# A change to a kernel

A Trainium2 kernel in raw Bass. Each change is traced through the code before it is run; then its result is given, and at the end why.

## The inputs

From the reference program:

~~~python
D_MODEL = 1024
BATCH = 1
SEQ = 256
DEPTH = 1
CHUNK = 64
EPS = 1e-6
GLA_HEADS = 4
GLA_DK = 64
GLA_DV = 128
GLA_GATE_RANK = 16
GLA_GATE_TAU = 16.0
GLA_GATE_BIAS_INIT = 2.0
ATT_HEADS = 8
ATT_DH = 64
N_BACK_CHUNKS = 8
BAND_CHUNKS = N_BACK_CHUNKS + 1
REL_CLIP = 256
MASK_VALUE = -1e30
N_EXPERTS = 32
TOP_K = 4
D_FF = D_MODEL
SWIGLU_ALPHA = 1.702
SWIGLU_LIMIT = 7.0
MOE_BLOCK = 256
GLA_QK_W = GLA_HEADS * GLA_DK
GLA_V_W = GLA_HEADS * GLA_DV
ATT_W = ATT_HEADS * ATT_DH
MIX_W = GLA_V_W + ATT_W
IN_SIZES = (GLA_QK_W, GLA_QK_W, GLA_V_W, GLA_GATE_RANK, GLA_V_W, ATT_W, ATT_W, ATT_W)
IN_W = sum(IN_SIZES)
IN_SPLITS = [int(s) for s in np.cumsum(IN_SIZES)[:-1]]
kernel_name = "hybrid_gla_bandattn_moe_block"
_drawn_inputs = setup_inputs
def setup_inputs(seed: int = 0) -> dict:
    key = jax.random.key(seed)
    ks = jax.random.split(key, 17)
    f32 = jnp.float32
    L, D = DEPTH, D_MODEL
    nrm = lambda k, shape, s: jax.random.normal(k, shape, f32) * s
    return {
        "x": nrm(ks[0], (BATCH, SEQ, D), 1.0),
        "norm1_g": 1.0 + nrm(ks[1], (L, D), 0.02),
        "w_in": nrm(ks[2], (L, D, IN_W), D ** -0.5),
        "gla_gate_up": nrm(ks[3], (L, GLA_GATE_RANK, GLA_QK_W), GLA_GATE_RANK ** -0.5),
        "gla_gate_bias": GLA_GATE_BIAS_INIT + nrm(ks[4], (L, GLA_QK_W), 0.1),
        "gla_norm_g": 1.0 + nrm(ks[5], (L, GLA_DV), 0.02),
        "q_norm_g": 1.0 + nrm(ks[6], (L, ATT_DH), 0.02),
        "k_norm_g": 1.0 + nrm(ks[7], (L, ATT_DH), 0.02),
        "rel_bias": nrm(ks[8], (L, ATT_HEADS, 2 * REL_CLIP + 1), 0.3),
        "w_out": nrm(ks[9], (L, MIX_W, D), MIX_W ** -0.5),
        "norm2_g": 1.0 + nrm(ks[10], (L, D), 0.02),
        "router_w": nrm(ks[11], (L, D, N_EXPERTS), D ** -0.5),
        "router_b": nrm(ks[12], (L, N_EXPERTS), 0.01),
        "moe_w_in": nrm(ks[13], (L, N_EXPERTS, D, 2 * D_FF), D ** -0.5),
        "moe_b_in": nrm(ks[14], (L, N_EXPERTS, 2 * D_FF), 0.01),
        "moe_w_out": nrm(ks[15], (L, N_EXPERTS, D_FF, D), D_FF ** -0.5),
        "moe_b_out": nrm(ks[16], (L, N_EXPERTS, D), 0.01),
    }
def setup_inputs(seed=0):
    import zlib
    import numpy as np
    out = dict(_drawn_inputs(seed))
    spreads = {}
    factors = {'q_norm_g': 3.012,
     'k_norm_g': 8.0,
     'moe_b_in': 8.0,
     'moe_b_out': 8.0,
     'gla_norm_g': 2.912,
     'router_b': 2.815}
    for name, (base, spread) in spreads.items():
        noise = np.random.default_rng([zlib.crc32(name.encode()), seed]).standard_normal(out[name].shape)
        drawn = base * np.exp(spread * noise) if base else spread * noise
        out[name] = __import__('jax').numpy.asarray(drawn.astype(out[name].dtype))
    for name, factor in factors.items():
        out[name] = (out[name] * factor).astype(out[name].dtype)
    return out
~~~

## The kernel

This version passes the check below. Parts that the changes do not touch are left out, as marked.

~~~python
import math
from contextlib import ExitStack
import concourse.bass as bass
from concourse import mybir
P = 128
D = 1024
S = 256
T = S // P
CHUNK = 64
NCH = S // CHUNK
KD = D // P
EPS = 1e-6
# ... lines 13 to 16 left out
NE, TOPK, F = 32, 4, 1024
ALPHA, LIMIT = 1.702, 7.0
SIG_LIMIT = 1.0 / (1.0 + math.exp(-ALPHA * LIMIT))
GROUP = 512
UNITS = 4
# ... lines 22 to 24 left out
PLACE = {g: i for i, g in enumerate(ORDER)}
GROUP_COL = (1552, 2064, 2576, 0, 512, 1040)
LR_COL = 1024
SLOTS = 64
ROUNDS = S // SLOTS
PAIRS = 2
EPI = 2 * PAIRS
ITERS = NE // EPI
SPARE_F = 2048
ROWS_IN, ROWS_OUT = 2, 4
# ... lines 35 to 50 left out
AX = mybir.AxisListType.X
def build(nc, x, norm1_g, w_in, gla_gate_up, gla_gate_bias, gla_norm_g, q_norm_g, k_norm_g,
          rel_bias, w_out, norm2_g, router_w, router_b, moe_w_in, moe_b_in, moe_w_out,
          moe_b_out, out):
    with ExitStack() as ctx:
        def sb(name, shape, dt=F32):
            return ctx.enter_context(nc.sbuf_tensor(name, shape, dt))
# ... lines 58 to 61 left out
                mixes = mix_parts[:, :]
        with nc.sbuf_tensor("split_parts", [P, 5 * SPARE_F], F32R) as split_parts:
            parts = split_parts[:, :]
        ring = sb("ring", [P, RING, CHUNK_F])
        acc = sb("acc", [P, T, D])
        area = sb("area", [P, 15104])
        bias_parts = sb("bias_parts", [P, 3 * D], BF16)
        ident = sb("ident", [P, P])
        later = sb("later", [P, P])
        earlier = sb("earlier", [P, P], BF16)
        ones16 = sb("ones16", [P, P], BF16)
        four_idents = sb("four_idents", [P, NE])
# ... lines 74 to 80 stand in the diff
        gains = sb("gains", [P, 19 + KD])
        w_router = sb("w_router", [P, KD, NE])
        b_router = sb("b_router", [P, NE])
        stat = sb("stat", [P, 128])
        gates = sb("gates", [P, T, NE])
        mask = sb("mask", [P, T, NE], BF16)
# ... lines 87 to 93 stand in the diff
        def part(base, off, *dims):
            n = 1
            for d in dims:
                n *= d
            v = base[:, off:off + n]
            if len(dims) == 1:
                return v
            names = "abc"[:len(dims)]
            return v.rearrange("p (%s) -> p %s" % (" ".join(names), " ".join(names)),
                               **{c: d for c, d in zip(names, dims)})
        def split_part(off, *dims):
            return part(parts, off, *dims)
# ... lines 106 to 146 left out
        extra = [part(area, at, CHUNK_F) for at in (0, 9216)]
# ... lines 148 to 150 left out
        x1 = part(area, 4096, 2, T, GROUP)
        x1T = part(area, 7168, KD, S)
# ... lines 153 to 158 left out
        pick = [part(area, 13632 + 256 * i, T, P) for i in range(PAIRS)]
        pick_gated = [part(area, 6144 + 256 * i, T, P) for i in range(PAIRS)]
        bias_pick = [part(area, 14400 + 64 * i, 64).bitcast(BF16) for i in range(PAIRS)]
        onehot = part(area, 14528, T * TOPK, NE)
        gated_hot = part(area, 14784, T * TOPK, NE)
        route_tmp = part(area, 15040, T, NE)
        bank = [ctx.enter_context(nc.psum_tensor(f"bank{i}", [P, 512], F32)) for i in range(8)]
# ... lines 166 to 205 left out
        x1T_psum, x1T_act, x1T_dve, logit_psum, top_ready, top_expd = map(
            sem, ("x1T_psum", "x1T_act", "x1T_dve", "logit_psum", "top_ready", "top_expd"))
        mask_ready, rank_psum, count_psum, slots_ready, flags_ready = map(
            sem, ("mask_ready", "rank_psum", "count_psum", "slots_ready", "flags_ready"))
        gated_ready, bias_pick_ready = map(sem, ("gated_ready", "bias_pick_ready"))
        chunks_used, route_ready, pack_psum, pack_ready, hidden_psum = map(
            sem, ("chunks_used", "route_ready", "pack_psum", "pack_ready", "hidden_psum"))
# ... lines 213 to 225 left out
        def flag_column(quad, rnd):
            return (rnd - 1) * ITERS + quad
        def all_rounds(eng, run, last=None, more=None):
# ... lines 229 to 233 left out
            with eng.If(eng.value_load(flags[0:1, 24:25], min_val=0, max_val=1) != 0):
# ... lines 235 to 238 left out
                for rnd in range(1, ROUNDS):
                    with eng.Fori(0, ITERS) as quad:
                        col = eng.snap(quad + (rnd - 1) * ITERS)
                        flag = eng.value_load(flags[0:1, bass.ds(col, 1)], min_val=0, max_val=1)
                        with eng.If(flag != 0):
                            it = eng.snap(done, min_val=ITERS, max_val=ITERS * ROUNDS)
                            run(it, quad, rnd)
# ... lines 246 to 258 left out
        def _(sp):
# ... lines 260 to 265 left out
            def fill(buf, full, quad, c, piece=None):
                job, r = divmod(c, JOB_CHUNKS)
                if r < IN_CHUNKS:
                    k, e = divmod(r, 2)
                    rows = slice(k * ROWS_IN * P, (k + 1) * ROWS_IN * P)
                    src = moe_w_in[0, bass.ds(quad * EPI + 2 * job + e, 1), rows, :]
                    src = src.rearrange("a (p b) f -> p a (b f)", b=ROWS_IN)
                else:
                    k, e = divmod(r - IN_CHUNKS, 2)
                    rows = slice(k * ROWS_OUT * P, (k + 1) * ROWS_OUT * P)
                    src = moe_w_out[0, bass.ds(quad * EPI + 2 * job + e, 1), rows, :]
# ... lines 277 to 282 left out
            def fill_ring(slot, quad, c):
                fill(ring[:, slot, :], ring_full[slot], quad, c)
            def fill_piece(slot, quad, c, i):
                fill(ring[:, slot, :], ring_full[slot] if i == PIECES[c] - 1 else piece_full[c][i], quad, c, i)
# ... lines 287 to 307 left out
            sp.dma_start(b_router[:, :], bass.AP(router_b.tensor, router_b.offset, [[0, P], [1, NE]]))\
# ... lines 309 to 355 left out
            def run(it, quad, rnd):
                first = static(it, 0)
                for c in range(RING if first else 0, ITER_CHUNKS):
                    if first and FIRST_EXTRA + RING <= c < 2 * RING:
                        continue
                    if static(it, ITERS - 1) and c in PIECES:
                        if c % 2 == 0:
                            sp.wait_ge(chunks_used, it * ITER_CHUNKS + c - RING + 2)
                            for i in range(PIECES[c]):
                                fill_piece(c % RING, quad, c, i)
                                fill_piece((c + 1) % RING, quad, c + 1, i)
                        continue
                    sp.wait_ge(chunks_used, it * ITER_CHUNKS + c - RING + 1)
                    fill_ring(c % RING, quad, c)
# ... lines 370 to 384 left out
        def _(pool):
            steps = [0]
            def step(ins):
                steps[0] += 1
                ins.then_inc(pool_step, 1)
                pool.wait_ge(pool_step, steps[0])
            step(pool.memset(ident[:, :], 0.0))
            step(pool.memset(eps[:, :], EPS))
            pool.affine_select(out=ident[:, :], in_=ident[:, :], compare_op=ALU.not_equal, fill=1.0,
                               base=0, pattern=[[-1, P]], channel_multiplier=1).then_inc(ident_ready, 1)
            pool.wait_ge(ident_ready, 1)
            step(pool.memset(ones[:, :], 1.0))
            step(pool.memset(w_lr, 0.0))
            pool.memset(gate_up, 0.0).then_inc(pads_ready, 1)
            step(pool.memset(chunk_of[:, :], 0.0))
            step(pool.memset(state[:, :, :, :], 0.0))
            step(pool.memset(chunk_of[0:64, 0:1], 1.0))
            step(pool.memset(chunk_of[64:128, 1:2], 1.0))
            step(pool.affine_select(out=later[:, :], in_=ones[:, :], compare_op=ALU.is_gt, fill=0.0,
                                    base=0, pattern=[[-1, P]], channel_multiplier=1))
            step(pool.affine_select(out=area[:, o:o + P], in_=ones[:, :], compare_op=ALU.is_gt, fill=0.0,
                                    base=0, pattern=[[1, P]], channel_multiplier=-1))
            step(pool.tensor_copy(earlier[:, :], area[:, o:o + P]))
            step(pool.tensor_copy(ones16[:, :], ones[:, :]))
# ... lines 409 to 415 stand in the diff
            step(pool.iota(pair_first[:, :], [[2, NE // 2]], base=0, channel_multiplier=0,
                           allow_small_or_imprecise_dtypes=True))
            for i in range(3):
                step(pool.iota(expert_diff[32 * i:32 * i + 32, :], [[-1, 2], [0, 64]], base=0,
                               channel_multiplier=1, allow_small_or_imprecise_dtypes=True))
            step(pool.memset(expert_diff[96:128, :], -5.0))
            pool.memset(bias_parts[96:128, :], 0.0).then_inc(consts_ready, 1)
            pool.wait_ge(bias_in, 48)
            pool.tensor_scalar(bias_raw[32:64, :], bias_raw[32:64, :], 1.0, None, ALU.add).then_inc(bias_one, 1)
        @block.scalar
        def _(act):
            act.dma_start(params[0:8, :], norm1_g[0].rearrange("(k p) -> k p", p=P)).then_inc(g1_in, 16)
            units = [0]
            def high_parts(count):
                for n in range(units[0], units[0] + count):
                    at, i = divmod(n, UNITS)
                    g = ORDER[at]
                    act.wait_ge(w_in_full[g] if at else w_first_full[i], 16)
                    if n >= SPLITS:
                        act.wait_ge(units_used, n - SPLITS + 1)
                    act.activation(w_high[n % SPLITS], w_buf[g][:, 2 * i:2 * i + 2, :], ACT.Copy)\
                        .then_inc(w_high_ready, 1)
                units[0] += count
            def hT_high_part(n):
                half, t = divmod(n, 2)
                act.wait_ge(hT_written, n + 1)
                act.activation(hT_high[:, 4 * half:4 * half + 4, t * P:(t + 1) * P],
                               hT[:, 4 * half:4 * half + 4, t * P:(t + 1) * P], ACT.Copy)\
                    .then_inc(hT_high_ready, 1)
            def sum_of_squares(t):
                act.wait_ge(x_in[t], 16)
                act.activation(x_squares[:, t, :], acc[:, t, :], ACT.Square, accum_out=stat[:, t:t + 1])\
                    .then_inc(sq1, 1)
            def project_out(g):
                at = PLACE[g]
                act.wait_ge(units_used, UNITS * (at + 1))
                for t in range(T):
                    act.activation(proj[:, t, g * GROUP:(g + 1) * GROUP], bank[4 + 2 * (at % 2) + t][:, :],
                                   ACT.Copy, scale=stat[:, t:t + 1]).then_inc(proj_ready, 1)
# ... lines 455 to 461 left out
            def roots(g):
                act.wait_ge(qk_summed, 2 * g + 2)
                act.activation(stat[:, 32 + 16 * g:48 + 16 * g], stat[:, 64 + 16 * g:80 + 16 * g], ACT.Sqrt,
                               bias=eps[:, 0:1], scale=1.0 / ADH).then_inc(qk_root, 1)
            def turned(n):
# ... lines 467 to 469 left out
                act.activation(dst[:, 2 * (n % 2):2 * (n % 2) + 2, :],
                               bank[(2, 3, 0, 1)[n]][:, :].rearrange("p (a b) -> p a b", a=2), ACT.Copy,
                               scale=gains[:, gain:gain + 1]).then_inc(qkT_ready, 1)
            def exps(t, heads):
                act.wait_ge(max_ready, t + 1)
                for h in heads:
                    ins = act.activation(scores[t][:, h, :], scores[t][:, h, :], ACT.Exp,
                                         bias=stat[:, 8 + 8 * t + h:9 + 8 * t + h],
                                         accum_out=stat[:, 96 + 8 * t + h:97 + 8 * t + h])
                    if h == AH - 1:
                        ins.then_inc(exp_ready, 1)
            def probs_turned(n):
                act.wait_ge(probT_psum, n + 1)
                dst = probT[0][:, 4 * (n % 2):4 * (n % 2) + 4, P * (n // 2):P * (n // 2) + P]
                act.activation(dst, bank[4 + n % 2][:, :].rearrange("p (a b) -> p a b", a=4), ACT.Copy)\
                    .then_inc(probT_ready, 1)
            mix_units = [0]
            def mix_high_parts(count):
                for u in range(mix_units[0], mix_units[0] + count):
                    if u >= SPLITS:
                        act.wait_ge(mix_units_used, u - SPLITS + 1)
                    act.activation(mix_high[u % SPLITS], mix_weights(u), ACT.Copy).then_inc(mix_high_ready, 1)
                mix_units[0] += count
            def heads_mixed(n):
                act.wait_ge(att_psum, n + 1)
                act.activation(mixT_high[:, 4 + 2 * n:6 + 2 * n, :], bank[n][:, :].rearrange("p (a b) -> p a b", a=2),
                               ACT.Copy).then_inc(att_ready, 1)
# ... lines 497 to 507 left out
            act.activation(stat[:, 2:4], stat[:, 0:2], ACT.Sqrt, bias=eps[:, 0:1], scale=1.0 / D).then_inc(root1, 1)
# ... lines 509 to 513 left out
            act.activation(lrT, bank[0][:, 0:S], ACT.Copy).then_inc(lr_ready, 1)
# ... lines 515 to 524 left out
            act.activation(bias_staged[2][0:96, :], bias_raw[0:96, :], ACT.Copy).then_inc(bias_high, 1)
# ... lines 526 to 532 left out
            act.activation(bias_staged[1][0:96, :], bias_raw[0:96, :], ACT.Copy).then_inc(bias_mid, 1)
# ... lines 534 to 546 left out
            act.activation(gla_qT, bank[2][:, :].rearrange("p (a b) -> p a b", a=2), ACT.Copy,
# ... lines 548 to 552 left out
            act.activation(stat[:, 24:32], bank[5][:, 0:8], ACT.Exp, scale=1.0 / GTAU).then_inc(rev_exp, 1)
# ... lines 554 to 588 left out
            act.activation(stat[:, 120:128], stat[:, 112:120], ACT.Sqrt, bias=eps[:, 0:1], scale=1.0 / GDV)\
# ... lines 590 to 593 left out
            for n in range(2):
                act.wait_ge(glaT_psum, n + 1)
                act.activation(mixT_high[:, 2 * n:2 * n + 2, :], bank[4 + n][:, :].rearrange("p (a b) -> p a b", a=2),
                               ACT.Copy, scale=gains[:, GN:GN + 1]).then_inc(glaT_ready, 1)
            mix_high_parts(2)
            def squares_of_x1(dh, t, into):
                act.wait_ge(x1_ready, 2 * dh + t + 1)
                act.activation(squares2[2 * dh + t], x1[:, dh, t, :], ACT.Square, accum_out=into).then_inc(sq2, 1)
            def x1_turned(n, t):
                act.wait_ge(x1T_psum, n)
                half = (n - 1) // 2
                act.activation(x1T[:, 4 * half:4 * half + 4, t * P:(t + 1) * P],
                               bank[2 + 2 * t + half][:, :].rearrange("p (a b) -> p a b", a=4), ACT.Copy).then_inc(x1T_act, 1)
            act.wait_ge(gla_low_ready, 2)
            for t in range(T):
                squares_of_x1(0, t, stat[:, 32 + t:33 + t])
            for t in range(T):
# ... lines 611 to 616 stand in the diff
            for t in range(T):
                act.activation(stat[:, 38 + t:39 + t], stat[:, 34 + t:35 + t], ACT.Sqrt, bias=stat[:, 36 + t:37 + t],
                               scale=1.0 / D).then_inc(root2, 1)
            act.wait_ge(top_ready, 1)
            for t in range(T):
                act.activation(top_exp[:, t, :], top_val[:, t, 0:TOPK], ACT.Exp, bias=stat[:, 4 + t:5 + t])\
                    .then_inc(top_expd, 1)
            def run(it, quad, rnd):
                for a in range(PAIRS):
                    j = it * PAIRS + a
                    for hf in range(2):
                        act.wait_ge(hidden_psum, 4 * j + 2 * hf + 1)
                        act.activation(sig[:, hf, :], bank[hf][:, :], ACT.Sigmoid, scale=ALPHA)\
                            .then_inc(sig_ready, 1)
                    for hf in range(2):
                        act.wait_ge(hiddenT_psum, 2 * j + hf + 1)
                        act.activation(actT[:, 4 * hf:4 * hf + 4, :],
                                       bank[4 + hf][:, :].rearrange("p (a b) -> p a b", a=4), ACT.Copy)\
                            .then_inc(hiddenT_ready, 1)
                        if hf == 0:
                            act.wait_ge(gatherT_psum, j + 1)
                            act.activation(gatherT, bank[0][:, 0:S], ACT.Copy).then_inc(gatherT_ready, 1)
                    for dh in range(2):
                        act.wait_ge(y_psum, 2 * j + dh + 1)
                        act.activation(y_sb[:, dh, :], bank[6 + dh][:, :], ACT.Copy).then_inc(y_ready, 1)
            all_rounds(act, run)
        @block.vector
        def _(dve):
            steps = [0]
            def step(ins):
                steps[0] += 1
                ins.then_inc(vec_step, 1)
                dve.wait_ge(vec_step, steps[0])
# ... lines 650 to 653 left out
            def low_parts(count):
                for n in range(units[0], units[0] + count):
                    at, i = divmod(n, UNITS)
                    g = ORDER[at]
# ... lines 658 to 662 left out
            def hT_quarter(n):
                half, t = divmod(n, 2)
                dve.wait_ge(hT_psum, n + 1)
                g = gains[:, G1 + 4 * half:G1 + 4 * half + 4].unsqueeze(2)
                dve.tensor_tensor(hT[:, 4 * half:4 * half + 4, t * P:(t + 1) * P],
                                  bank[2 * t + half][:, :].rearrange("p (c s) -> p c s", c=4),
                                  g.to_broadcast([P, 4, P]), ALU.mult).then_inc(hT_written, 1)
            def hT_low_part(n):
                half, t = divmod(n, 2)
                dve.wait_ge(hT_high_ready, n + 1)
                at = slice(4 * half, 4 * half + 4), slice(t * P, (t + 1) * P)
                dve.tensor_tensor(hT_low[:, at[0], at[1]], hT[:, at[0], at[1]], hT_high[:, at[0], at[1]],
                                  ALU.subtract).then_inc(hT_low_ready, 1)
            def sums(g):
                for t in range(T):
                    dve.wait_ge(qk_squared, 2 * g + t + 1)
                    dve.tensor_reduce(stat[:, 64 + 16 * g + 8 * t:72 + 16 * g + 8 * t],
                                      square[:, t * GROUP:(t + 1) * GROUP].rearrange("p (h d) -> p h d", h=AH),
                                      AX, ALU.add).then_inc(qk_summed, 1)
            def normalise(g):
                dve.wait_ge(qk_root, g + 1)
                r = stat[:, 32 + 16 * g:48 + 16 * g]
                step(dve.reciprocal(r, r))
                for t in range(T):
                    v = proj[:, t, g * GROUP:(g + 1) * GROUP].rearrange("p (h d) -> p h d", h=AH)
                    rs = stat[:, 32 + 16 * g + 8 * t:40 + 16 * g + 8 * t].unsqueeze(2)
                    dve.tensor_tensor(v, v, rs.to_broadcast([P, AH, ADH]), ALU.mult).then_inc(qk_normed, 1)
            def add_bias(t):
                if t == 0:
                    for b in range(2):
                        dve.wait_ge(score_psum, b + 1)
                        dve.scalar_tensor_tensor(scores[0][:, b::2, :], bank[b][:, :].rearrange("p (a k) -> p a k", a=4),
                                                 ADH ** -0.5, rel[0][:, b::2, ::-1], ALU.mult, ALU.add)\
                            .then_inc(score_ready, 1)
                else:
                    for n in range(4):
                        b, half = n % 2, n // 2
                        dve.wait_ge(score_psum, 3 + n)
                        dve.scalar_tensor_tensor(scores[1][:, 4 * half + b:4 * half + b + 3:2, :],
                                                 bank[n][:, :].rearrange("p (a k) -> p a k", a=2),
                                                 ADH ** -0.5, rel[1][:, 4 * half + b:4 * half + b + 3:2, ::-1],
                                                 ALU.mult, ALU.add).then_inc(score_ready, 1)
            def maxima(t):
                dve.wait_ge(score_ready, (2, 6)[t])
                m = stat[:, 8 + 8 * t:16 + 8 * t]
                step(dve.tensor_reduce(m, scores[t], AX, ALU.max))
                dve.tensor_scalar(m, m, -1.0, None, ALU.mult).then_inc(max_ready, 1)
            def scale_probs(t):
                dve.wait_ge(exp_ready, t + 1)
                r = stat[:, 96 + 8 * t:104 + 8 * t]
                step(dve.reciprocal(r, r))
                dve.tensor_tensor(scores[t], scores[t], r.unsqueeze(2).to_broadcast([P, AH, P * (t + 1)]), ALU.mult)\
# ... lines 715 to 734 left out
            dve.reciprocal(stat[:, 0:2], stat[:, 2:4]).then_inc(rstd1, 1)
# ... lines 736 to 747 left out
            for t in range(T):
                ins = dve.scalar_tensor_tensor(z[:, t, :], bank[1][:, t * S:(t + 1) * S], stat[:, t:t + 1], gate_bias,
                                               ALU.mult, ALU.add)
# ... lines 751 to 765 left out
            dve.tensor_tensor(w_router[:, :, :], w_router[:, :, :],
                              gains[:, G2:G2 + KD].unsqueeze(2).to_broadcast([P, KD, NE]), ALU.mult)\
# ... lines 768 to 773 left out
            for t in range(T):
                step(dve.memset(rel[t][0:CHUNK, :, 0:CHUNK], MASK_VALUE))
# ... lines 776 to 784 left out
            dve.tensor_tensor(k_dec, proj[:, :, GQK * GROUP + 256:GQK * GROUP + 512], decay_tok, ALU.mult)\
# ... lines 786 to 791 left out
            for n in range(NCH):
                t, c = divmod(n, 2)
                ub = bank[2 * c + t]
                for pr in range(2):
                    for b in range(2):
# ... lines 797 to 800 left out
                        else:
                            ins = dve.scalar_tensor_tensor(state[rows, n, pr, cols], state[rows, n - 1, pr, cols],
                                                           stat[rows, 24 + 4 * pr + n:25 + 4 * pr + n], u,
                                                           ALU.mult, ALU.add)
# ... lines 805 to 820 left out
            dve.tensor_tensor(out_gate, out_gate, proj[:, :, 5 * GROUP:6 * GROUP], ALU.mult).then_inc(gate_applied, 1)
            heads_low(1)
            mix_low_parts(1)
            for t in range(T):
                dve.wait_ge(gla_squared, t + 1)
                dve.tensor_reduce(stat[:, 112 + 4 * t:116 + 4 * t],
                                  square[:, t * GROUP:(t + 1) * GROUP].rearrange("p (h d) -> p h d", h=GH),
                                  AX, ALU.add).then_inc(gla_summed, 1)
            dve.wait_ge(gla_root, 1)
            step(dve.reciprocal(stat[:, 120:128], stat[:, 120:128]))
            mix_low_parts(1)
            dve.wait_ge(gate_applied, 1)
            for t in range(T):
                for h in range(GH):
                    cols = slice(h * GDV, (h + 1) * GDV)
                    ins = dve.scalar_tensor_tensor(gla_o[:, t, cols], bank[2 + t][:, cols],
                                                   stat[:, 120 + 4 * t + h:121 + 4 * t + h],
                                                   out_gate[:, t, cols], ALU.mult, ALU.mult)
                ins.then_inc(gla_normed, 1)
            mix_low_parts(2)
            for n in range(2):
                dve.wait_ge(glaT_ready, n + 1)
                dve.scalar_tensor_tensor(mixT_low[:, 2 * n:2 * n + 2, :],
                                         bank[4 + n][:, :].rearrange("p (a b) -> p a b", a=2), gains[:, GN:GN + 1],
                                         mixT_high[:, 2 * n:2 * n + 2, :], ALU.mult, ALU.subtract).then_inc(gla_low_ready, 1)
            mix_low_parts(3)
            def residual(dh, t):
                dve.wait_ge(mix_psum, 2 if dh == 0 else 3 + t)
                dve.tensor_tensor(x1[:, dh, t, :], bank[(6, 7, 0, 1)[2 * t + dh]][:, :],
                                  acc[:, t, dh * GROUP:(dh + 1) * GROUP], ALU.add).then_inc(x1_ready, 1)
            def choose():
                dve.wait_ge(logit_psum, 1)
                for t in range(T):
                    ins = dve.scalar_tensor_tensor(route_tmp[:, t, :], bank[7][:, t * NE:(t + 1) * NE], stat[:, t:t + 1],
                                                   b_router[:, :], ALU.mult, ALU.add)
                step(ins)
                for t in range(T):
                    ins = dve.max(top_val[:, t, :], route_tmp[:, t, :])
                step(ins)
# ... lines 860 to 872 stand in the diff
                dve.tensor_scalar(bias_pick[a], expert_diff[:, :], pair_first[:, bass.ds(quad * PAIRS + a, 1)], None,
                                  ALU.is_equal).then_inc(bias_pick_ready, 1)
            for t in range(T):
                residual(0, t)
            dve.wait_ge(sq2, 2)
            dve.tensor_scalar(stat[:, 36:38], stat[:, 32:34], 1.0 / D, EPS, ALU.mult, ALU.add).then_inc(sq2_bias, 1)
            pick_biases(0, 0)
# ... lines 880 to 893 stand in the diff
            def later_slots():
                for r in range(1, ROUNDS):
                    ins = dve.tensor_scalar(slot_of[:, :, r, :], slot_of[:, :, 0, :], -1.0 * SLOTS * r, None, ALU.add)
                step(ins)
            def find_rounds():
                dve.wait_ge(count_psum, 1)
                step(dve.tensor_reduce(counts[0:1, 32:40], bank[5][0:1, 0:NE].rearrange("p (q e) -> p q e", e=EPI),
                                       AX, ALU.max))
                for r in range(1, ROUNDS):
                    dve.tensor_scalar(flags[0:1, flag_column(0, r):flag_column(0, r) + ITERS], counts[0:1, 32:40],
                                      float(SLOTS * r), None, ALU.is_gt)
                step(dve.tensor_reduce(counts[0:1, 40:41], counts[0:1, 32:40], AX, ALU.max))
                dve.tensor_scalar(flags[0:1, 24:25], counts[0:1, 40:41], float(SLOTS), None, ALU.is_gt)\
                    .then_inc(flags_ready, 1)
            def spread_gates():
                dve.wait_ge(top_expd, 2)
                step(dve.tensor_reduce(stat[:, 4:6], top_exp[:, :, :], AX, ALU.add))
                step(dve.reciprocal(stat[:, 4:6], stat[:, 4:6]))
                step(dve.tensor_tensor(top_exp[:, :, :], top_exp[:, :, :],
                                       stat[:, 4:6].unsqueeze(2).to_broadcast([P, T, TOPK]), ALU.mult))
                for t in range(T):
                    ins = dve.tensor_tensor(gated_hot[:, TOPK * t:TOPK * (t + 1), :], onehot[:, TOPK * t:TOPK * (t + 1), :],
                                            top_exp[:, t, :].unsqueeze(2).to_broadcast([P, TOPK, NE]), ALU.mult)
                step(ins)
                for t in range(T):
                    ins = dve.tensor_reduce(gates[:, t, :], gated_hot[:, TOPK * t:TOPK * (t + 1), :].rearrange("p k e -> p e k"),
                                      AX, ALU.add)
                step(ins)
            def route(j, a, quad, rnd, gated):
                for e in range(2):
                    for t in range(T):
                        n = quad * EPI + 2 * a + e
                        at = slot_of[:, t, rnd, bass.ds(n, 1)]
                        if gated:
                            ins = dve.tensor_scalar(pick_gated[a][:, t, e * SLOTS:(e + 1) * SLOTS], slot_iota[:, :],
                                                    at, gates[:, t, bass.ds(n, 1)], ALU.is_equal, ALU.mult)
                        else:
                            ins = dve.tensor_scalar(pick[a][:, t, e * SLOTS:(e + 1) * SLOTS], slot_iota[:, :],
                                                    at, stat[:, t:t + 1], ALU.is_equal, ALU.mult)
                ins.then_inc(gated_ready if gated else route_ready, 1)
            def packed(j, a):
                for n in range(2):
                    dve.wait_ge(pack_psum, 2 * j + n + 1)
                    g = gains[:, G2ROW + 4 * n:G2ROW + 4 * n + 4].unsqueeze(2)
                    dve.tensor_tensor(xeT[a][:, 4 * n:4 * n + 4, :], bank[6 + n][:, :].rearrange("p (c s) -> p c s", c=4),
                                      g.to_broadcast([P, 4, P]), ALU.mult).then_inc(pack_ready, 1)
            def hidden(j):
                for hf in range(2):
# ... lines 942 to 946 left out
                    dve.scalar_tensor_tensor(sig[:, hf, :], sig[:, hf, :], SIG_LIMIT, lin_c[:, hf, :], ALU.min, ALU.mult)\
                        .then_inc(gate_ready, 1)
                    dve.wait_ge(gate_ready, 2 * j + hf + 1)
                    dve.scalar_tensor_tensor(act_t[:, hf, :], bank[hf][:, :], LIMIT, sig[:, hf, :], ALU.min, ALU.mult)\
                        .then_inc(hidden_ready, 1)
            def combine(j):
                for n in range(4):
                    dh, t = divmod(n, 2)
                    if n:
                        dve.wait_ge(comb_psum, 3 * j + n)
                    else:
                        dve.wait_ge(chunks_used, JOB_CHUNKS * (j + 1))
                    v = acc[:, t, dh * GROUP:(dh + 1) * GROUP]
                    so_far = x1[:, dh, t, :] if static(j, 0) else v
                    dve.tensor_tensor(v, bank[4 + n][:, :], so_far, ALU.add).then_inc(comb_added, 1)
            def run(it, quad, rnd):
                j = it * PAIRS
                first = static(it, 0)
# ... lines 965 to 971 stand in the diff
                    packed(0, 0)
                    spread_gates()
                    find_rounds()
                route(j + 1, 1, quad, rnd, False)
                route(j, 0, quad, rnd, True)
                route(j + 1, 1, quad, rnd, True)
                if not first:
                    packed(j, 0)
                hidden(j)
                packed(j + 1, 1)
                combine(j)
# ... lines 983 to 991 left out
        def _(pe):
            def keep_warm(count):
                for n in range(count):
                    pe.matmul(bank[7][:, 0:P], ident[:, :], ident[:, :], start=True, stop=True)
            pe.wait_ge(ident_ready, 1)
            pe.wait_ge(g1_in, 16)
            pe.transpose(bank[6][:, 0:KD], params[0:KD, :], ident[0:KD, 0:KD]).then_inc(g1_turned, 1)
            keep_warm(3)
            for half in range(2):
                for t in range(T):
                    pe.wait_ge(x_in[t], 16)
                    for k in range(4 * half, 4 * half + 4):
                        ins = pe.transpose(bank[2 * t + half][:, (k % 4) * P:(k % 4 + 1) * P],
                                           acc[:, t, k * P:(k + 1) * P], ident[:, :])
                    ins.then_inc(hT_psum, 1)
            keep_warm(4)
            def project(g, between):
                at = PLACE[g]
                if at >= 2:
                    pe.wait_ge(proj_ready, 2 * (at - 1))
                for i in range(UNITS):
                    n = at * UNITS + i
                    pe.wait_ge(w_low_ready, n + 1)
                    high, low = w_high[n % SPLITS], w_low[n % SPLITS]
                    for t in range(T):
                        if at == 0:
                            pe.wait_ge(hT_low_ready, 2 * (i // 2) + t + 1)
                        for kk in range(2):
                            k = 2 * i + kk
                            for h, w in ((hT_high, high), (hT_high, low), (hT_low, high)):
                                ins = pe.matmul(bank[4 + 2 * (at % 2) + t][:, :], h[:, k, t * P:(t + 1) * P], w[:, kk, :],
# ... lines 1023 to 1035 left out
            def turn_params():
                pe.wait_ge(params_in, 16 * 7)
                pe.transpose(bank[2][:, 0:19], params[0:19, :], ident[0:19, 0:19])
                for b in range(ROWS_IN):
                    ins = pe.transpose(bank[3][:, b:KD:ROWS_IN], row_gains[:, b::ROWS_IN], ident[32:36, 32:36])
# ... lines 1041 to 1046 left out
            def turn(g, banks):
# ... lines 1048 to 1052 left out
                for pr in range(4):
                    for t in range(T):
                        ins = pe.transpose(bank[banks[pr // 2]][:, (pr % 2) * S + t * P:(pr % 2) * S + (t + 1) * P],
                                           proj[:, t, g * GROUP + pr * P:g * GROUP + (pr + 1) * P], ident[:, :])
                    if pr % 2:
                        ins.then_inc(qkT_psum, 1)
            def turn_gla_q():
                pe.wait_ge(proj_ready, 2 * PLACE[GQK] + 2)
                pe.wait_ge(qkT_ready, 2)
                for pr in range(2):
                    for t in range(T):
                        c = GQK * GROUP + pr * P
                        ins = pe.transpose(bank[2][:, pr * S + t * P:pr * S + (t + 1) * P], proj[:, t, c:c + P], ident[:, :])
# ... lines 1066 to 1077 left out
            def score(t):
# ... lines 1079 to 1084 left out
                for half in range(1 if t == 0 else 2):
                    width = 4 if t == 0 else 2
                    for i in range(width):
                        pr = half * width + i
                        for b in range(2):
                            rows = slice(64 * b, 64 * b + 64)
                            ins = pe.matmul(bank[2 * half + b][:, i * keys:(i + 1) * keys],
# ... lines 1092 to 1108 left out
            def turn_probs(t, kt, banks):
                for h in range(AH):
                    ins = pe.transpose(bank[banks[h // 4]][:, (h % 4) * P:(h % 4 + 1) * P],
                                       scores[t][:, h, kt * P:(kt + 1) * P], ident[:, :])
# ... lines 1113 to 1140 left out
            pe.wait_ge(probT_dve, 2)
            for pr in range(4):
                for b in range(2):
                    h = 2 * pr + b
                    o_ = bank[pr // 2][64 * b:64 * b + 64, (pr % 2) * S:(pr % 2) * S + S]
                    vc = AV * GROUP + h * ADH
                    pe.matmul(o_, proj[:, 0, vc:vc + ADH], probT[0][:, h, :], start=True, stop=False)
                    ins = pe.matmul(o_[:, P:S], proj[:, 1, vc:vc + ADH], probT[1][:, h, :], start=False, stop=True)
                if pr % 2:
                    ins.then_inc(att_psum, 1)
            def hidden_bias(j, a, first):
                pe.wait_ge(bias_pick_ready, j + 1)
                if first:
                    pe.wait_ge(bias_placed, 16 * 9)
                    pe.wait_ge(x1_ready, 4)
                    pe.wait_ge(x1T_act, 3)
                else:
                    pe.wait_ge(hidden_ready, 2 * j)
                    pe.wait_ge(gatherT_ready, j)
                for n in range(4):
                    pe.matmul(bank[n][:, :], bias_pick[a], bias_parts[:, n * GROUP:(n + 1) * GROUP],
                              start=True, stop=False, skip_group_check=True)
            def mix(count):
                for u in range(mix_units[0], mix_units[0] + count):
                    pair, dh = MIX_UNITS[u]
                    pe.wait_ge(mix_low_ready, u + 1)
                    if u < 4:
                        pe.wait_ge(att_low_ready, 1 if u == 0 else 2)
                    else:
                        pe.wait_ge(gla_low_ready, pair + 1)
                    high, low = mix_high[u % SPLITS], mix_low[u % SPLITS]
                    for t in range(T):
                        for kk in range(2):
                            k = 2 * pair + kk
                            for m, w in ((mixT_high, high), (mixT_high, low), (mixT_low, high)):
                                ins = pe.matmul(bank[(6, 7, 0, 1)[2 * t + dh]][:, :], m[:, k, t * P:(t + 1) * P], w[:, kk, :],
                                                start=(k == 4 and m is mixT_high and w is high),
                                                stop=(k == 3 and m is mixT_low))
                        if pair == 1 and t == 0:
                            ins.then_inc(mix_psum, 1)
                    ins.then_inc(mix_psum if pair == 1 else mix_units_used, 1)
                mix_units[0] += count
            def turn_x1(t, half):
                pe.wait_ge(x1_ready, 2 * half + t + 1)
                for k in range(4):
                    ins = pe.transpose(bank[2 + 2 * t + half][:, k * P:(k + 1) * P],
                                       x1[:, half, t, k * P:(k + 1) * P], ident[:, :])
                ins.then_inc(x1T_psum, 1)
            def logits(half):
                for i in range(4):
                    k = 4 * half + i
                    ins = pe.matmul(bank[6][32 * i:32 * i + 32, 0:S], w_router[:, k, :], x1T[:, k, :],
                                    start=(half == 0), stop=(half == 1), skip_group_check=True)
                if half:
                    ins.then_inc(logitT_psum, 1)
            mix_units = [0]
            pe.wait_ge(proj_ready, 12)
            mix(3)
            pe.wait_ge(gla_normed, 2)
            for h in range(GH):
                for t in range(T):
                    ins = pe.transpose(bank[4 + h // 2][:, (h % 2) * S + t * P:(h % 2) * S + (t + 1) * P],
                                       gla_o[:, t, h * GDV:(h + 1) * GDV], ident[:, :])
                if h % 2:
                    ins.then_inc(glaT_psum, 1)
            mix(4)
            pe.wait_ge(gla_low_ready, 2)
            turn_x1(0, 0)
            turn_x1(1, 0)
            mix(1)
            pe.wait_ge(router_scaled, 1)
            pe.wait_ge(x1T_act, 2)
# ... lines 1213 to 1219 stand in the diff
                    pe.matmul(bank[6][:, 0:P], ident[:, :], ident[:, :], start=True, stop=True)
            logits(1)
            pe.wait_ge(logitT_ready, 1)
            for t in range(T):
                ins = pe.matmul(bank[7][:, t * NE:(t + 1) * NE], logits_T[:, t * P:(t + 1) * P], four_idents[:, :],
                                start=True, stop=True)
            ins.then_inc(logit_psum, 1)
            hidden_bias(0, 0, True)
            keep_idle_warm(7)
            pe.wait_ge(mask_ready, 1)
            pe.matmul(bank[4][:, 0:NE], earlier[:, :], mask[:, 0, :], start=True, stop=True)
            pe.matmul(bank[4][:, NE:2 * NE], ones16[:, :], mask[:, 0, :], start=True, stop=False)
            pe.matmul(bank[4][:, NE:2 * NE], earlier[:, :], mask[:, 1, :], start=False, stop=True).then_inc(rank_psum, 1)
            pe.matmul(bank[5][0:1, 0:NE], ones16[:, 0:1], mask[:, 0, :], start=True, stop=False)
            pe.matmul(bank[5][0:1, 0:NE], ones16[:, 0:1], mask[:, 1, :], start=False, stop=True).then_inc(count_psum, 1)
            keep_idle_warm(6)
            def pack(j, a, first):
                pe.wait_ge(route_ready, j + 1)
                if not first and a == 0:
                    pe.wait_ge(comb_added, 4 * j)
                for c in range(KD):
                    rows, b = divmod(c, ROWS_IN)
                    at = (rows % 2) * ROWS_IN * P + b
                    for t in range(T):
                        ins = pe.matmul(bank[6 + c // 4][:, (c % 4) * P:(c % 4 + 1) * P],
                                        x1[:, rows // 2, t, at:at + ROWS_IN * P - 1:ROWS_IN], pick[a][:, t, :],
# ... lines 1246 to 1250 left out
            def chunk(c, first):
                return extra[c - FIRST_EXTRA] if first and FIRST_EXTRA <= c < RING else ring[:, c % RING, :]
# ... lines 1253 to 1261 left out
            def arrived(it, c, first):
                if first and FIRST_EXTRA <= c < RING:
# ... lines 1264 to 1267 left out
            def up(it, j, a, first):
                if first:
# ... lines 1270 to 1272 left out
                for k in range(KD):
# ... lines 1274 to 1279 left out
                    for n in (0, 2, 1, 3):
                        for e in range(2):
                            f = b * 2 * F + n * GROUP
                            ins = pe.matmul(bank[n][64 * e:64 * e + 64, :], xeT[a][:, k, 64 * e:64 * e + 64],
                                            chunk(c + e, first)[:, f:f + GROUP],
# ... lines 1285 to 1289 left out
            def turn(j, a, hf):
                pe.wait_ge(hidden_ready, 2 * j + hf + 1)
                for i in range(4):
                    ins = pe.transpose(bank[4 + hf][:, i * P:(i + 1) * P], act_t[:, hf, i::ROWS_OUT], ident[:, :])
# ... lines 1294 to 1296 left out
            def turn_gates(j, a):
                pe.wait_ge(gated_ready, j + 1)
                for t in range(T):
                    ins = pe.transpose(bank[0][:, t * P:(t + 1) * P], pick_gated[a][:, t, :], ident[:, :])
# ... lines 1301 to 1309 left out
            def down(it, j, a, first):
# ... lines 1311 to 1340 left out
            def run(it, quad, rnd):
                first = static(it, 0)
                j = it * PAIRS
                if not first:
                    pack(j, 0, False)
                up(it, j, 0, first)
                pack(j + 1, 1, False)
                if not first:
# ... lines 1349 to 1352 left out
                down(it, j, 0, first)
# ... lines 1354 to 1381 left out
~~~

## The check

Each version is built for the chip and then run in the instruction-level simulator with its race detector on. The run must end, and the outputs must be finite and agree with the reference within bounds. A version can fail by a data race, a semaphore race, a deadlock, NaN or inf, wrong values, a read of memory that it has not written, or a refusal by the build. The simulator fills memory that was never written with NaN and refuses most reads of bytes that still belong to an earlier tile. The race detector takes semaphore waits and drains, with what follows from them, as order. Queue order serves between TensorE's matmuls and transposes, except in the row-tile case below; on another engine it does not order a compute instruction's write after an earlier compute instruction's read, whatever the distance. It also counts as data races, when nothing orders them, two engines on one PSUM bank and 32-partition quadrant, reads included; two matmuls from different row tiles of one tiling mode into one bank and quadrant; and two Pool instructions in which different Q7 cores both read or both write the same 16 partitions, the cores being counted from each operand's start partition. A wait on an engine's compute instruction covers its earlier compute instructions. Most reads of SBUF or PSUM bytes last written under another tensor's name are refused, padding included.

## Change 1, to the kernel above

~~~diff
--- before.py
+++ after.py
@@ -74,7 +74,8 @@
         ones = sb("ones", [P, P])
         chunk_of = sb("chunk_of", [P, 2])
         eps = sb("eps", [P, 1])
-        slot_iota = sb("slot_iota", [P, SLOTS])
+        slot_count = sb("slot_count", [P, SLOTS + 1])
+        slot_iota = slot_count[:, 1:]
         expert_iota = sb("expert_iota", [P, NE])
         expert_diff = sb("expert_diff", [P, P])
         pair_first = sb("pair_first", [P, NE // 2])
@@ -87,7 +88,7 @@
         slot_of = sb("slot_of", [P, T, ROUNDS, NE])
         top_val = sb("top_val", [P, T, 8])
         top_idx = sb("top_idx", [P, T, 8], U32)
-        top_idx_f = sb("top_idx_f", [P, T, 8])
+        first_scale = sb("first_scale", [P, T, 2])
         top_exp = sb("top_exp", [P, T, TOPK])
         counts = sb("counts", [1, 64])
         flags = sb("flags", [1, 32], I32)
@@ -409,7 +410,7 @@
             for i in range(4):
                 step(pool.tensor_copy(four_idents[32 * i:32 * i + 32, :], ident[32 * i:32 * i + 32, 32 * i:32 * i + 32]))
             step(pool.memset(later[64:128, 0:64], 0.0))
-            step(pool.iota(slot_iota[:, :], [[1, SLOTS]], base=1, channel_multiplier=0,
+            step(pool.iota(slot_count[:, :], [[1, SLOTS + 1]], base=0, channel_multiplier=0,
                            allow_small_or_imprecise_dtypes=True))
             step(pool.iota(expert_iota[:, :], [[1, NE]], base=0, channel_multiplier=0,
                            allow_small_or_imprecise_dtypes=True))
@@ -611,6 +612,9 @@
                 x1_turned(t + 1, t)
             squares_of_x1(1, 0, stat[:, 34:35])
             x1_turned(3, 0)
+            act.wait_ge(x1T_psum, 4)
+            act.activation(x1T[:, 6:8, P:S], bank[5][:, 256:512].rearrange("p (a b) -> p a b", a=2), ACT.Copy)\
+                .then_inc(x1T_act, 1)
             squares_of_x1(1, 1, stat[:, 35:36])
             act.wait_ge(sq2, 4)
             act.wait_ge(sq2_bias, 1)
@@ -860,13 +864,14 @@
                 for t in range(T):
                     ins = dve.max_index(top_idx[:, t, :], top_val[:, t, :], route_tmp[:, t, :])
                 step(ins)
-                step(dve.tensor_copy(top_idx_f[:, :, :], top_idx[:, :, :]))
                 step(dve.tensor_tensor(onehot.rearrange("p (t k) e -> p t k e", t=T),
                                        expert_iota[:, :].unsqueeze(1).unsqueeze(1).to_broadcast([P, T, TOPK, NE]),
-                                       top_idx_f[:, :, 0:TOPK].unsqueeze(3).to_broadcast([P, T, TOPK, NE]),
+                                       top_idx[:, :, 0:TOPK].unsqueeze(3).to_broadcast([P, T, TOPK, NE]),
                                        ALU.is_equal))
-                dve.tensor_reduce(mask[:, :, :], onehot.rearrange("p (t k) e -> p t e k", t=T), AX, ALU.max)\
-                    .then_inc(mask_ready, 1)
+                hot = onehot.rearrange("p (t k) e -> p t k e", t=T)
+                two = gated_hot[:, 0:T * 2, :].rearrange("p (t k) e -> p t k e", t=T)
+                step(dve.tensor_tensor(two, hot[:, :, 0:2, :], hot[:, :, 2:4, :], ALU.max))
+                dve.tensor_tensor(mask[:, :, :], two[:, :, 0, :], two[:, :, 1, :], ALU.max).then_inc(mask_ready, 1)
                 dve.tensor_scalar(stat[:, 4:6], top_val[:, :, 0:1].rearrange("p t o -> p (t o)"), -1.0, None, ALU.mult)\
                     .then_inc(top_ready, 1)
             def pick_biases(a, quad):
@@ -880,14 +885,26 @@
             for t in range(T):
                 residual(1, t)
             dve.wait_ge(x1T_psum, 4)
-            dve.tensor_copy(x1T[:, 4:8, P:S], bank[5][:, :].rearrange("p (a b) -> p a b", a=4)).then_inc(x1T_dve, 1)
+            dve.tensor_copy(x1T[:, 4:6, P:S], bank[5][:, 0:256].rearrange("p (a b) -> p a b", a=2)).then_inc(x1T_dve, 1)
             dve.wait_ge(root2, 2)
             dve.reciprocal(stat[:, 0:2], stat[:, 38:40]).then_inc(rstd2, 1)
             dve.wait_ge(logitT_psum, 1)
             dve.tensor_copy(logits_T, bank[6][:, 0:S]).then_inc(logitT_ready, 1)
             dve.wait_ge(rstd2, 1)
             choose()
-            dve.wait_ge(rank_psum, 1)
+            def route_first():
+                dve.wait_ge(mask_ready, 1)
+                step(dve.tensor_tensor(first_scale[:, :, :], mask[:, :, 0:2],
+                                       stat[:, 0:2].unsqueeze(2).to_broadcast([P, T, 2]), ALU.mult))
+                at = pick[0].rearrange("p t (e s) -> p t e s", e=2)
+                rank = bank[4][:, 0:T * NE].rearrange("p (t e) -> p t e", t=T)[:, :, 0:2]
+                dve.wait_ge(rank_psum, 1)
+                step(dve.tensor_tensor(at, rank.unsqueeze(3).to_broadcast([P, T, 2, SLOTS]),
+                                       slot_count[:, 0:SLOTS].unsqueeze(1).unsqueeze(1).to_broadcast([P, T, 2, SLOTS]),
+                                       ALU.is_equal))
+                dve.tensor_tensor(at, at, first_scale[:, :, :].unsqueeze(3).to_broadcast([P, T, 2, SLOTS]), ALU.mult)\
+                    .then_inc(route_ready, 1)
+            route_first()
             dve.scalar_tensor_tensor(slot_of[:, :, 0, :], bank[4][:, 0:T * NE].rearrange("p (t e) -> p t e", t=T), 1.0,
                                      mask[:, :, :], ALU.add, ALU.mult).then_inc(slots_ready, 1)
             dve.wait_ge(slots_ready, 1)
@@ -965,7 +982,8 @@
                 if not first:
                     dve.wait_ge(comb_psum, 3 * j)
                     pick_biases(0, quad)
-                route(j, 0, quad, rnd, False)
+                if not first:
+                    route(j, 0, quad, rnd, False)
                 pick_biases(1, quad)
                 if first:
                     later_slots()
@@ -1213,7 +1231,7 @@
             logits(0)
             turn_x1(0, 1)
             turn_x1(1, 1)
-            pe.wait_ge(x1T_act, 3)
+            pe.wait_ge(x1T_act, 4)
             pe.wait_ge(x1T_dve, 1)
             def keep_idle_warm(count):
                 for n in range(count):
~~~

### Trace

1. The diff, in order.
 - `slot_iota` becomes the view `slot_count[:, 1:]` of a [128, 65] tensor.
 - `top_idx_f` [P, T, 8] goes and `first_scale` [P, T, 2] arrives.
 - The Pool iota now fills `slot_count` from base 0 with 65 entries.
 - ScalarE gains a copy of `bank[5][:, 256:512]` into `x1T[:, 6:8, P:S]`, which increments `x1T_act`.
 - In `choose()` the index cast goes, so `top_idx` feeds the compare directly. The mask reduction becomes two `max` operations, staged in `gated_hot`.
 - The VectorE copy of bank 5 shrinks to columns 0:256 and `x1T[:, 4:6, P:S]`.
 - `route_first()` is new: it reads bank 4, writes `pick[0]` and increments `route_ready`. The first trip's `route(j, 0, ...)` is guarded off.
 - TensorE waits for `x1T_act` at 4 instead of 3.

2. Do the old users of `slot_iota` still see the values 1 to 64? The iota runs 0..64 over 65 columns, and `slot_count[:, 1:]` is 1..64. `route` reads `slot_iota[:, :]`, a slice of a view, of width 64. `route_first` reads `slot_count[:, 0:SLOTS]`, which is 0..63. All 65 columns are written by the iota inside a `step`, before the pool's `consts_ready` increment. This closes. Space grows by 4 bytes for `slot_count` and shrinks by 48 bytes with `top_idx_f` replaced by `first_scale`.

3. Is a U32 operand next to an F32 operand legal and exact in the `is_equal`? The Trainium skill says that VectorE computes in FP32 internally and converts integer operands, exactly below 2^24. Expert indices are 0..31. `max_index` writes all eight columns of `top_idx` for both t, and its `step(ins)` is the wait. A wait on the last instruction covers the earlier one. No other printed line names `top_idx_f`.

4. Does the mask keep its value? `onehot` is [P, 8, 32], with t outermost and k next. `hot[:, :, 0:2, :]` and `hot[:, :, 2:4, :]` hold k = 0,1 and k = 2,3. Their maximum goes to `two`, which is [P, 2, 2, 32] in `gated_hot[:, 0:4, :]`. The second maximum joins the two halves into `mask`. The result is the maximum over four k, as before, with exact 0 and 1 in bf16.
 `gated_hot` occupies area columns 14784..15039, `onehot` 14528..14783 and `route_tmp` 15040..15103, so none overlap. `spread_gates` later rewrites `gated_hot`. The read of `two` before it increments `mask_ready`, and `route_first` waits `mask_ready >= 1` on the same engine, which orders that later write. Earlier tenants of these area columns are in left-out lines.

5. Is the first selection equal to the old one? The old form was `slot_of = (rank + 1) * mask`, compared with 1..64 and scaled by `stat[:, t]`. The new form is `rank == 0..63`, times `mask * stat`. For a routed token both match at slot rank+1. For an unrouted one both give 0. `rank` takes experts 0:2, which are n = quad*4 + 2*0 + e at quad 0. `pick[0]` splits as (e s) with s = 64, matching `e * SLOTS`. Ranks of 64 and above match nothing in either form.
 Operands: only `rank` comes from PSUM, so the rule of one PSUM tensor input per VectorE instruction holds. `first_scale` is written under `step`, and `at` is written under `step` before the in-place product.

6. Does `route_ready` still count right? `route_first` adds 1 for j = 0, and the first run skips `route(0, 0)`, so `route(1, 1)` adds the second. `pack(j, a)` waits `j + 1`. On the second trip, j = 2 gives 3. This closes. Bank 4 is read after `rank_psum >= 1`. TensorE's following printed work is in banks 5 and 6, so no writer of bank 4 is seen there.

7. The ScalarE and VectorE split of bank 5. Who fills it? `turn_x1(1, 1)` has t = 1, half = 1 and writes `bank[2 + 2 * t + half]`, which is bank 5. It is the fourth call, so `x1T_psum` reaches 4 with it. Is each reader ordered after the writer?
 ScalarE: `act.wait_ge(x1T_psum, 4)`, then it reads `bank[5][:, 256:512]`.
 VectorE: `dve.wait_ge(x1T_psum, 4)`, then it reads `bank[5][:, 0:256]`.
 Both are ordered after TensorE, and the destinations `x1T[:, 6:8, P:S]` and `x1T[:, 4:6, P:S]` are disjoint.

8. Are the two readers ordered against each other? They touch the same bank and all four quadrants; only the columns differ. The Trainium skill's PSUM page counts ScalarE-read with VectorE-read on one bank × quadrant as a collision, even with disjoint columns, and the check counts reads too.
 Order ScalarE first: its copy increments `x1T_act`. VectorE between its `residual(1, t)` and its copy waits only on `mix_psum` and `x1T_psum`, and neither is raised by that copy.
 Order VectorE first: its copy increments `x1T_dve`, whose printed wait is TensorE's `pe.wait_ge(x1T_dve, 1)`. ScalarE's wait just before its copy is `x1T_psum`, raised by TensorE before either reader starts.
 So no chain runs either way.

9. Could an indirect edge exist? VectorE's next wait, `root2 >= 2`, does follow the ScalarE copy in queue order, but it stands after the VectorE read of bank 5, too late. ScalarE's later `sq2_bias` wait is met by an increment that precedes `residual(1, t)`, and it also follows ScalarE's own copy. The code before the change had one reader of bank 5 here, VectorE alone, so the pair is new.

10. The rest of the `x1T_act` protocol. `x1_turned` contributes 3 increments and the new copy a fourth; TensorE waits for 4 and `x1T_dve` 1 before `logits(1)`. `hidden_bias` waits 3, already met. No cycle appears: ScalarE's wait for `x1T_psum` 4 needs `residual(1, 1)`, whose VectorE predecessors wait on `sq2 >= 2`, given by the first two squares already issued. The count matmul into bank 5 comes after TensorE's waits for both readers.

11. Weighing. Routing arithmetic, operand types and counts hold as printed. The new concurrent ScalarE and VectorE reads of bank 5, released by the same `x1T_psum` value with no semaphore between them, are an unordered PSUM bank conflict on every schedule as the detector judges order. The forecast is a data race on bank 5, ahead of anything else.

Verdict before the run: it fails with a data race (chance of passing: 4 in 100).

### Result

The version failed with a data race.

~~~text
PsumBankConflict: PSUM bank conflict (core 0): Activation READ(bank5) and the earlier DVE READ(bank5) both use PSUM bank 5, partitions 0-31, and nothing orders them: the earlier instruction is DVE instruction #118 and engine Activation is only synchronized with DVE instructions through #117.
Prior Instruction I-2052 : DVE TensorCopy wait:S[x1T_psum]>=4 out=[dt.float32@area_set+8320:[[15104, 128], [256, 2], [1, 128]]] in=[dt.float32@bank5_set:[[512, 128], [1, 256]]]  update:S[x1T_dve]++1
Current Instruction I-1415 : ACT Activation wait:S[x1T_psum]>=4 out=[dt.float32@area_set+8832:[[15104, 128], [256, 2], [1, 128]]] in=[dt.float32@bank5_set+256:[[512, 128], [1, 256]], 0, 1, 0] func=ActivationFunctionType.Copy  update:S[x1T_act]++1
~~~

## Trying a fix

Step 8 found it: ACT I-1415 and DVE I-2052 both wait only for `x1T_psum` 4 and read bank 5, partitions 0-31 included. The halves need separate banks; bank 4 is free after `x1T_act` 2, and a wait between the copies would serialise the split.

~~~diff
--- before.py
+++ after.py
@@ -614,5 +614,5 @@
             x1_turned(3, 0)
             act.wait_ge(x1T_psum, 4)
-            act.activation(x1T[:, 6:8, P:S], bank[5][:, 256:512].rearrange("p (a b) -> p a b", a=2), ACT.Copy)\
+            act.activation(x1T[:, 6:8, P:S], bank[4][:, 256:512].rearrange("p (a b) -> p a b", a=2), ACT.Copy)\
                 .then_inc(x1T_act, 1)
             squares_of_x1(1, 1, stat[:, 35:36])
@@ -1202,5 +1202,6 @@
                 pe.wait_ge(x1_ready, 2 * half + t + 1)
                 for k in range(4):
-                    ins = pe.transpose(bank[2 + 2 * t + half][:, k * P:(k + 1) * P],
+                    b = 4 if t == 1 and half == 1 and k >= 2 else 2 + 2 * t + half
+                    ins = pe.transpose(bank[b][:, k * P:(k + 1) * P],
                                        x1[:, half, t, k * P:(k + 1) * P], ident[:, :])
                 ins.then_inc(x1T_psum, 1)
~~~

ScalarE then reads bank 4 and VectorE bank 5. TensorE's wait for `x1T_act` 2 precedes the new transposes and covers ScalarE's earlier read of bank 4; its wait for 4 precedes the rank matmuls there. No count or space changes, and the last transpose still raises `x1T_psum`. The remaining risk is a fault hidden behind this one, likely around `gated_hot` or `pick[0]`, whose earlier tenants are in left-out lines. Chance of passing: 86 in 100.

The patched version passed the check.

The pass confirms that separate banks remove the conflict, on the simulator only, as the patched version was not run on a chip. It cures the fault and keeps both copies free to overlap, at the price of 256 columns of bank 4. That bank had VectorE readers too, which the forecast does not name; `pe.wait_ge(gla_low_ready, 2)` orders them. The doubt about `gated_hot` and `pick[0]` rested on left-out lines, and no fault showed there.

## Why change 1 failed

The deciding rule is in the check's text and in the Trainium skill's PSUM page: two engines on one bank and 32-partition quadrant conflict, reads included, and disjoint columns do not help. Before the change VectorE alone evacuated the transposes that `turn_x1(1, 1)` puts in this bank. A chip would be harmed if the reads overlap: the skill gives `PSUM_COLLISION` on 20 of 20 executes for such a pair, with mostly wrong data. This kernel on a chip was not run.

The trace in hindsight. Step 8 decided it, and step 9 rightly found `root2` too late to help.

Step 6 is false in "TensorE's following printed work is in banks 5 and 6". `pack` also writes bank 7, `up` writes banks 0 to 3, and `turn` writes `bank[4 + hf]`, bank 4 included. That write is held by `pe.wait_ge(hidden_ready, 2 * j + hf + 1)`, raised by VectorE after its rank reads, so no fault follows.

Step 4 left earlier tenants of the `gated_hot` columns to left-out lines. The patched version leaves the routing, mask and iota edits as they were, and its pass settles those doubts for the check.

To carry over. When the evacuation of one PSUM bank is split between ScalarE and VectorE, look for a chain of waits that orders one reader after the other, or give each its own bank or its own 32-partition quadrants; disjoint columns and a shared wait on the TensorE writer do not separate them.
